# A change to a kernel

A Trainium2 kernel in Tile for eight cores. Each change is traced through the code before it is run; then its result is given, and at the end why.

## The inputs

From the reference program:

~~~python
D_MODEL = 1024
BATCH = 1
SEQ = 256
DEPTH = 2
HEAD_DIM = 64
RWKV_HEADS = (D_MODEL // 2) // HEAD_DIM
FOX_HEADS = (D_MODEL // 2) // HEAD_DIM
RWKV_WIDTH = RWKV_HEADS * HEAD_DIM
FOX_WIDTH = FOX_HEADS * HEAD_DIM
MIX_WIDTH = RWKV_WIDTH + FOX_WIDTH
DECAY_LORA = int(max(32, round(1.8 * RWKV_WIDTH ** 0.5 / 32) * 32))
AAA_LORA = int(max(32, round(1.8 * RWKV_WIDTH ** 0.5 / 32) * 32))
GATE_LORA = int(max(32, round(0.6 * RWKV_WIDTH ** 0.8 / 32) * 32))
RWKV_COLS = 3 * RWKV_WIDTH + DECAY_LORA + AAA_LORA + GATE_LORA
FOX_COLS = 3 * FOX_WIDTH + FOX_HEADS
IN_COLS = RWKV_COLS + FOX_COLS
FOX_BLOCK = 128
CONV_WIDTH = 31
D_FF = 2816
N_EXPERTS = 8
TOP_K = 2
D_FF_EXPERT = 3584
LN_EPS = 1e-5
GN_EPS = 64e-5
DEEPNORM_ALPHA = (2.0 * DEPTH) ** 0.25
DEEPNORM_BETA = (8.0 * DEPTH) ** -0.25
N_EVEN = (DEPTH + 1) // 2
N_ODD = DEPTH // 2
kernel_name = "hybrid_rwkv7_fox_conformer_moe_deepnorm"
~~~

The reference program's inputs, by name, type and shape, before any split over the cores:

~~~text
x: bfloat16 [1, 256, 1024]
mix_w_in: bfloat16 [1, 1024, 3240]
rwkv_mu: bfloat16 [1, 1696]
rwkv_w0: bfloat16 [1, 512]
rwkv_w_up: bfloat16 [1, 32, 512]
rwkv_a0: bfloat16 [1, 512]
rwkv_a_up: bfloat16 [1, 32, 512]
rwkv_g_up: bfloat16 [1, 96, 512]
rwkv_k_k: bfloat16 [1, 8, 64]
rwkv_k_a: bfloat16 [1, 8, 64]
rwkv_r_k: bfloat16 [1, 8, 64]
rwkv_gn_g: bfloat16 [1, 8, 64]
rwkv_gn_b: bfloat16 [1, 8, 64]
fox_b_f: bfloat16 [1, 8]
mix_w_out: bfloat16 [1, 1024, 1024]
mix_ln_g: bfloat16 [1, 1024]
mix_ln_b: bfloat16 [1, 1024]
ffn_w_gate: bfloat16 [1, 1024, 2816]
ffn_w_up: bfloat16 [1, 1024, 2816]
ffn_w_down: bfloat16 [1, 2816, 1024]
ffn_ln_g: bfloat16 [1, 1024]
ffn_ln_b: bfloat16 [1, 1024]
conv_w_pw1: bfloat16 [1, 1024, 2048]
conv_b_pw1: bfloat16 [1, 2048]
conv_w_dw: bfloat16 [1, 31, 1024]
conv_b_dw: bfloat16 [1, 1024]
conv_ln_g: bfloat16 [1, 1024]
conv_ln_b: bfloat16 [1, 1024]
conv_w_pw2: bfloat16 [1, 1024, 1024]
conv_b_pw2: bfloat16 [1, 1024]
conv_post_ln_g: bfloat16 [1, 1024]
conv_post_ln_b: bfloat16 [1, 1024]
moe_w_router: bfloat16 [1, 1024, 8]
moe_w_gate: bfloat16 [1, 8, 1024, 3584]
moe_w_up: bfloat16 [1, 8, 1024, 3584]
moe_w_down: bfloat16 [1, 8, 3584, 1024]
moe_ln_g: bfloat16 [1, 1024]
moe_ln_b: bfloat16 [1, 1024]
~~~

## The kernel

This version passes the check below. Parts that the changes do not touch are left out, as marked.

~~~python
import math
import numpy as np
import concourse.bass as bass
from concourse import mybir
F32 = mybir.dt.float32
BF16 = mybir.dt.bfloat16
F32R = mybir.dt.float32r
U32 = mybir.dt.uint32
ACT = mybir.ActivationFunctionType
ALU = mybir.AluOpType
AX = mybir.AxisListType
ALPHA = 4.0 ** 0.25
LN_EPS = 1e-5
GN_EPS = 64e-5
KAPPA = -math.exp(-0.5)
NB = 7
FFB = 512
def input_shard_spec():
    ax = ("core_a", "core_b", "hbm")
    return {
        "rwkv_w0": (None, ax),
        "rwkv_w_up": (None, None, ax),
# ... lines 23 to 46 left out
    def within(b):
        return (s // b) == (t // b)
# ... lines 49 to 70 left out
def kernel(tc, ins, outs):
# ... lines 72 to 77 left out
    NTB = tb_np.shape[1]
    NTF = tf_np.shape[1]
# ... lines 80 to 82 left out
    I = {k: v for k, v in ins.items()}
    big_cm = tc.sbuf_pool(name="big", bufs=1)
    big = big_cm.__enter__()
    ps_cm = tc.psum_pool(name="ps", bufs=8)
    psp = ps_cm.__enter__()
    cnt = [0]
    def ps(dt=F32):
        cnt[0] += 1
        n = 512 if dt == F32 else 1024
        return psp.tile([128, n], dt, name="ps%d" % cnt[0], tag="ps")
    BLK = 8192
    class Region:
        def __init__(self, base, size):
            self.base, self.size, self.cur = base, size, 0
        def tile(self, shape, dt, name):
            nb = int(np.prod(shape[1:])) * (2 if dt == BF16 else 4)
            nb = (nb + 31) // 32 * 32
            assert self.cur + nb <= self.size, (name, self.cur, nb, self.size)
            t = big.tile(list(shape), dt, name=name, offset=self.base + self.cur)
            self.cur += nb
            return t
        def reset(self, at=0):
            self.cur = at
    MW = 18 * BLK
# ... lines 107 to 109 left out
    PT = misc.tile
    TB = PT([128, NTB], BF16, "TB")
    TF = PT([128, NTF], F32, "TF")
    o = 0
    mk = {}
    TBO = {}
# ... lines 116 to 124 left out
    aI = [TB[:, o + 512:o + 640], TB[:, o + 640:o + 768]]
    identb = mk["ident"]
    identf, onesf, quarter = TF[:, 0:128], TF[:, 128:256], TF[:, 256:384]
    X3 = PT([128, 8, 256], BF16, "X3")
    E5 = PT([128, 2, 20], BF16, "E5")
    regZ = Region(misc.base + misc.cur, 28 * 512)
    misc.cur += 28 * 512
    ZT = regZ.tile
    D2 = [None, None]
    D2[1] = PT([128, 2, 1024], BF16, "D2b")
    d1 = [ZT([32, 8, 128], BF16, "d1a"), PT([32, 8, 128], BF16, "d1b")]
    pp = PT([128, 2, 1024], BF16, "pp")
    yall = PT([128, 2, 128], BF16, "yall")
    x_own = ZT([32, 1024], BF16, "x_own")
    lnq = PT([128, 9, 256], BF16, "lnq")
    pcol = PT([128, 60], BF16, "pcol")
    pc = PT([128, 60], F32, "pc")
    zeros = PT([128, 2], F32, "zeros")
    zq = PT([128, 256], F32, "zq")
# ... lines 144 to 148 left out
    wA = regE.tile([128, 8, 545], BF16, "wA")
    xs = regE.tile([128, 2, 1024], BF16, "xs")
    xT = regE.tile([128, 8, 256], BF16, "xT")
    w_out = regE.tile([128, 8, 1024], BF16, "w_out")
    fg = regE.tile([128, 8, 352], BF16, "fg")
    fu = regE.tile([128, 8, 352], BF16, "fu")
    fd = regE.tile([128, 3, 1024], BF16, "fd")
    x1T = regE.tile([128, 8, 8, 32], BF16, "x1T")
    D2[0] = misc.tile([128, 2, 1024], BF16, "D2a")
    RT = regC.tile
# ... lines 159 to 164 left out
    def col(c, p0, n, src, eng=None, w=1):
        (eng or nc.gpsimd).dma_start(out=pcol[p0:p0 + n, c:c + w], in_=src)
    def colv(src1d):
        return src1d.unsqueeze(1)
    def wseg(dst, src):
        return nc.sync.dma_start(out=wA[:, :, dst[0]:dst[1]], in_=src.rearrange("(c p) f -> p c f", p=128))
    mhalf = PT([128, 1], F32, "mhalf")
    nc.vector.memset(pcol[:], 0.0)
    nc.vector.memset(mhalf[:], -0.5)
    onesr = RT([64, 256], F32, "onesr")
    nc.vector.memset(onesr[:], 1.0)
# ... lines 176 to 192 left out
    with tc.issue_after(r_w.ins):
# ... lines 194 to 196 left out
        col(5, 0, 64, colv(I["rwkv_k_k"][0, 0, :]), nc.scalar)
        nc.scalar.dma_start(out=wA[:, :, 544:545], in_=win[0, :, bass.ds(pid_a + 3232, 1)].rearrange("(c p) f -> p c f", p=128))
    nc.sync.dma_start(out=TF[:], in_=tf_d[:, :])
    for q in range(2):
# ... lines 201 to 203 left out
    wseg((256, 352), win[0, :, 1600:1696])
    nc.gpsimd.dma_start(out=gnb[:, 0, :], in_=I["rwkv_gn_g"][0, :, :].broadcast_to([128, 64]))
    nc.gpsimd.dma_start(out=gnb[:, 1, :], in_=I["rwkv_gn_b"][0, :, :].broadcast_to([128, 64]))
    iot8 = PT([128, 8], F32, "iot8")
    nc.gpsimd.iota(iot8[:], [[1, 8]], base=0, channel_multiplier=0, allow_small_or_imprecise_dtypes=True)
# ... lines 209 to 222 left out
    for n, nm in enumerate(names):
        nc.sync.dma_start(out=lnq[:, n, :], in_=I[nm][0].rearrange("(j f) -> j f", j=4).unsqueeze(1).broadcast_to([4, 32, 256]))
    col2 = PT([128, 60], BF16, "pcol2")
    pc2 = PT([128, 60], F32, "pc2")
# ... lines 227 to 235 left out
    def gate(d, g):
        if g is not None:
            tc.add_manual_dep(d.ins, g.ins.name, mybir.DependencyInfo(mybir.DependencyClass.Sync, mybir.DependencyReason.DATA), reason="pace")
    blk = {}
    NSL = 15
    def load_blk(i, g=None):
        e, k = i // 3, i % 3
        off = (i % NSL) * BLK
        if k < 2:
            if k == 0:
                t = big.tile([128, 8, 896], BF16, name="blk%d" % i, offset=off)
# ... lines 247 to 250 left out
        else:
            t = big.tile([128, 4, 1024], BF16, name="blk%d" % i, offset=off)
            wd_ = I["moe_w_down"][0, e]
            gate(nc.sync.dma_start(out=t[:, 0:3, :], in_=wd_[64:448, :].rearrange("(c p) f -> p c f", p=128)), g)
            gate(nc.sync.dma_start(out=t[:, 3, :], in_=wd_[0:128, :]), g)
        blk[i] = t
    for i in range(3):
        load_blk(i)
    cc_cm = tc.collective(
        replica_groups=[list(range(8))],
        shared_outs=[d1[0][:], x1T[:], D2[0][:], d1[1][:], X3[:], D2[1][:]], sems=8)
    mm = nc.tensor.matmul
    tr = nc.tensor.transpose
    def transpose_x(src, dst, dve=False, q=False):
        for hc in range(2):
            for h in range(2):
                pt = ps(BF16)
                for c in range(4):
                    cc_ = hc * 4 + c
                    g_ = tr(pt[:, c * 128:(c + 1) * 128], tokcols(src, h, cc_) if q else src[:, h, cc_ * 128:(cc_ + 1) * 128], identb)
                o_ = dst[:, hc * 4:hc * 4 + 4, h * 128:(h + 1) * 128]
                i_ = pt[:, 0:512].rearrange("p (c t) -> p c t", c=4)
                if h == 0 or dve:
                    nc.vector.tensor_copy(o_, i_)
                else:
                    nc.scalar.copy(o_, i_)
        return g_
    identr = RT([128, 128], F32R, "identr")
    ones_r = RT([128, 64], F32R, "ones_r")
    def proj(c0, n, pout, po=0):
        for c in range(8):
            mm(pout[po:po + n, 0:256], wA[:, c, c0:c0 + n], xT[:, c, :], start=(c == 0), stop=(c == 7))
    dummy = RT([1, 1], F32, "dummy")
    omu = RT([128, 4], F32, "omu")
    hw = RT([128, 4], F32, "hw")
    kk2 = RT([64, 2], F32R, "kk2")
    cs = RT([64, 257], F32, "cs")
    zrow = ZT([1, 3, 256], F32, "zrow")
    vwa = RT([128, 256], F32, "vwa")
    kr = RT([128, 256], F32, "kr")
    wdad = RT([128, 256], BF16, "wdad")
    thw = RT([64, 256], F32, "thw")
    tha = RT([64, 256], F32, "tha")
    k0 = kr[0:64, :]
    sq = RT([64, 256], F32R, "sq")
    mb = RT([64, 6], F32, "mb")
    KH = KAPPA * 0.5
    Et = RT([64, 2, 129], F32, "Et")
    En = RT([64, 256], F32, "En")
    rn = RT([128, 2], F32, "rn")
    dg = RT([128, 2, 128], F32R, "dg")
    r0 = RT([64, 256], F32, "r0")
    kkn = RT([64, 256], F32, "kkn")
    uu = RT([64, 256], F32, "uu")
    k2 = RT([64, 256], F32, "k2")
    b2 = RT([64, 256], F32, "b2")
    KR = RT([64, 2, 2, 128], F32R, "KR")
    Bn = RT([64, 256], F32R, "Bn")
    Kk = RT([64, 256], F32R, "Kk")
    qk = ZT([64, 2, 256], BF16, "qk")
    V = nc.vector
    A_ = nc.scalar.activation
    def c2(ap):
        return ap.rearrange("p (c t) -> p c t", c=2)
    def pcc(a, b):
        V.tensor_copy(pc[:, a:b], pcol[:, a:b])
    def om(i):
        V.tensor_scalar(omu[:, i:i + 1], pc[:, i:i + 1], -1.0, 1.0, ALU.mult, ALU.add)
    def sh1(pg, n, ci, dst):
        return A_(dst[0:n, :], pg[0:n, 0:256], ACT.Identity, scale=omu[0:n, ci:ci + 1])
    def sh2(pg, n, ci, dst):
        return V.scalar_tensor_tensor(dst[0:n, 1:256], pg[0:n, 0:255], pc[0:n, ci:ci + 1], dst[0:n, 1:256], ALU.mult, ALU.add)
    def shift(pg, n, ci, dst):
        sh1(pg, n, ci, dst)
        return sh2(pg, n, ci, dst)
    early = tc.manual_schedule(engines={mybir.EngineType.PE, mybir.EngineType.DVE, mybir.EngineType.Activation, mybir.EngineType.Pool})
    early.__enter__()
    V.memset(cs[:, 0:1], 0.0)
    A_(dummy[:], mhalf[0:1, :], ACT.Exp)
    transpose_x(xs, xT, dve=True)
    pcc(1, 2)
    om(1)
    p2 = ps()
    proj(128, 128, p2)
    p1 = ps()
    proj(0, 128, p1)
    sh1(p2, 128, 1, vwa)
    pcc(3, 5)
    V.tensor_scalar(hw[0:64, 0:2], pc[0:64, 3:5], 0.5, None, ALU.mult)
    pcc(0, 1)
    om(0)
    sh2(p2, 128, 1, vwa)
    A_(wdad[64:96, :], vwa[64:96, :], ACT.Tanh)
    V.tensor_copy(wdad[96:128, :], vwa[96:128, :])
    pw = ps()
    mm(pw[0:64, 0:256], w_up[64:96, :], wdad[64:96, :], start=True, stop=True)
    pa = ps()
    mm(pa[0:64, 0:256], w_up[96:128, :], wdad[96:128, :], start=True, stop=True, tile_position=(96, 0))
    pcc(5, 6)
    V.tensor_tensor(kk2[:, 0:1], pc[0:64, 5:6], pc[0:64, 5:6], ALU.mult)
    V.tensor_tensor(kk2[:, 1:2], pc[0:64, 5:6], pc[0:64, 5:6], ALU.mult)
    pcc(26, 27)
    sh1(p1, 128, 0, kr)
    A_(thw[:], pw[0:64, 0:256], ACT.Tanh, scale=0.5, bias=hw[0:64, 0:1])
    A_(tha[:], pa[0:64, 0:256], ACT.Tanh, scale=0.5, bias=hw[0:64, 1:2])
    sh2(p1, 128, 0, kr)
    V.tensor_tensor(sq[:], k0, k0, ALU.mult)
    pss = ps()
    pF = ps()
    p4 = ps()
    for c in range(8):
        if c == 7:
            for i in range(2):
                mm(pss[:, 2 * i:2 * i + 2], sq[:, 128 * i:128 * i + 128], kk2[:], start=True, stop=True)
        mm(pF[0:1, 0:256], wA[:, c, 544:545], xT[:, c, :], start=(c == 0), stop=(c == 7))
    V.tensor_tensor_scan(cs[:, 1:257], onesr[:], thw[:], 0.0, ALU.add, ALU.add)
    V.tensor_scalar(rn[:], pss[:, 0:4:2], 1e-24, None, ALU.max)
    pow_i = nc.gpsimd.tensor_tensor(rn[:], rn[:], mhalf[:].broadcast_to([128, 2]), ALU.pow)
    mids = cs[:, 64:257:128]
    V.tensor_scalar(mb[:, 0:2], mids, -KH, None, ALU.mult)
    V.tensor_scalar(mb[:, 2:4], mids, KH, None, ALU.mult)
    V.tensor_scalar(mb[:, 4:5], cs[:, 192:193], cs[:, 64:65], KH, ALU.subtract, ALU.mult)
    nc.scalar.copy(r0[:], kr[64:128, :])
    for i in range(2):
        A_(En[:, 128 * i:128 * i + 128], cs[:, 128 * i + 1:128 * i + 129], ACT.Exp, scale=-KH, bias=mb[:, 2 + i:3 + i])
        A_(Et[:, i, :], cs[:, 128 * i:128 * i + 129], ACT.Exp, scale=KH, bias=mb[:, i:i + 1])
    A_(mb[:, 5:6], mb[:, 4:5], ACT.Exp)
    V.tensor_copy(identr[:], identf)
    V.tensor_copy(ones_r[:], onesf[:, 0:64])
    for i in range(2):
        V.tensor_scalar(dg[:, i, :], identf, rn[:, i:i + 1], None, ALU.mult)
    V.tensor_scalar(zrow[:, 0], pF[0:1, 0:256], pc[0:1, 26:27], None, ALU.add)
    A_(zrow[:, 1], zrow[:, 0], ACT.Abs)
    A_(zrow[:, 1], zrow[:, 1], ACT.Exp, scale=-1.0)
    A_(zrow[:, 1], zrow[:, 1], ACT.Ln, bias=1.0)
    A_(dummy[:], mhalf[0:1, :], ACT.Exp)
    V.tensor_tensor(KR[:, :, 1, :], c2(r0[:]), Et[:, :, 1:129], ALU.mult)
    pbc = ps()
    for c in range(8):
        if c == 7:
            mm(pbc[0:64, 0:256], ones_r[:], dg[:].rearrange("p a b -> p (a b)"), start=True, stop=True)
        mm(p4[:, 0:256], wA[:, c, 352:480], xT[:, c, :], start=(c == 0), stop=(c == 7))
    for _ in range(6):
        mm(pbc[64:128, 256:512], identb[:, 0:64], xT[:, 0, :], start=True, stop=True, tile_position=(0, 64), skip_group_check=True)
    V.scalar_tensor_tensor(kkn[:], k0, pc[0:64, 5:6], pbc[0:64, 0:256], ALU.mult, ALU.mult)
    V.scalar_tensor_tensor(b2[:], tha[:], 1.0, kkn[:], ALU.add, ALU.mult)
    V.scalar_tensor_tensor(Bn[:], b2[:], -0.5, En[:], ALU.mult, ALU.mult)
    V.tensor_tensor(KR[:, :, 0, :], c2(kkn[:]), Et[:, :, 0:128], ALU.mult)
    pM = [ps(), ps()]
    pB = [ps(), ps()]
    ch = [slice(0, 128), slice(128, 256)]
    fl = lambda ap: ap.rearrange("p a b -> p (a b)")
    for i in range(2):
        mm(pM[i][:, 128:256], KR[:, i, 0, :], Bn[:, ch[i]], start=True, stop=True)
        mm(pM[i][:, 0:128], Bn[:, ch[i]], KR[:, i, 0, :], start=True, stop=True)
    pcc(6, 8)
    pcc(2, 3)
    om(2)
    V.tensor_scalar(hw[0:64, 2:3], pc[0:64, 6:7], 0.5, None, ALU.mult)
    V.tensor_scalar(hw[0:64, 3:4], pc[0:64, 6:7], -0.5, 1.0, ALU.mult, ALU.add)
    nc.gpsimd.tensor_scalar(uu[:], tha[:], hw[0:64, 2:3], hw[0:64, 3:4], ALU.mult, ALU.add)
    nc.gpsimd.tensor_tensor(k2[:], k0, uu[:], ALU.mult)
    nc.gpsimd.tensor_tensor(Kk[:], k2[:], En[:], ALU.mult)
    def two(ap):
        return ap.rearrange("p (a t) -> p a t", a=2)
    ML = [[None] * 4 for _ in range(2)]
    LO = [[None] * 3 for _ in range(2)]
    for i in range(2):
        for l in range(4):
            ML[i][l] = RT([128, 2, 128], F32R, "ML%d_%d" % (i, l))
        for l in range(3):
            LO[i][l] = RT([128, 2, 128], F32R, "LO%d_%d" % (i, l))
    RT3 = Region(3 * BLK, 2 * BLK).tile
    PP = [[RT3([128, 2, 128], F32R, "PP%d_%d" % (i, l)) for l in range(2)] for i in range(2)]
    WV = [ML[0][0], ML[1][0]]
    A24 = RT3([128, 2, 2, 128], F32R, "A24")
    A3 = RT3([128, 2, 128], F32R, "A3")
    m16 = TB[:, TBO["u16"]:TBO["u16"] + 256].rearrange("p (a t) -> p a t", a=2)
    for i in range(2):
        nc.vector.tensor_tensor(ML[i][0][:], two(pM[i][:, 0:256]), m16, ALU.mult)
    early.__exit__(None, None, None)
    early = tc.manual_schedule(engines={mybir.EngineType.PE})
    early.__enter__()
    nc.scalar.activation(qk[:, 0], p4[0:64, 0:256], ACT.Copy, scale=0.125)
    nc.scalar.copy(qk[:, 1], p4[64:128, 0:256])
    rawM = [RT3([128, 256], F32, "rawM%d" % i) for i in range(2)]
    for i in range(2):
        nc.scalar.copy(rawM[i][:], pM[i][:, 0:256])
    for i in range(2):
        nc.gpsimd.tensor_tensor(PP[i][0][:], ML[i][0][:], identf.unsqueeze(1).broadcast_to([128, 2, 128]), ALU.add)
    def ev(i, o_, i_):
        if i == 0:
            nc.vector.tensor_copy(o_, i_)
        else:
            nc.scalar.copy(o_, i_)
    cur = [0, 0]
    def diag2(p):
        return p[:].rearrange("p (a t) -> p a t", a=4)[:, 0:4:3, :]
    def addP(i, lA, rA, lB, rB, last=False):
        pq = ps()
        old, new = PP[i][cur[i]], PP[i][1 - cur[i]]
        dv = i == 0
        mm(pq[:, 0:256], lA, rA, start=True, stop=dv, skip_group_check=True)
        if not dv:
            mm(pq[:, 0:256], identr[:], fl(old[:]), start=False, stop=True, skip_group_check=True)
        if not last:
            mm(pq[:, 256:512], lB, rB, start=True, stop=dv, skip_group_check=True)
            if not dv:
                mm(pq[:, 256:512], identr[:], fl(old[:]), start=False, stop=True, skip_group_check=True)
        src = pq[:, 0:128] if last else diag2(pq)
        d = new[:, 0, :] if last else new[:]
        o_ = old[:, 0, :] if last else old[:]
        if dv:
            nc.vector.tensor_tensor(d, src, o_, ALU.add)
        else:
            nc.scalar.copy(d, src)
        cur[i] = 1 - cur[i]
    def upd(i, ml):
        old = PP[i][cur[i]]
        addP(i, ml[:, 1, :], fl(old[:]), old[:, 0, :], fl(ml[:]))
    def sqr(i, lv):
        o_ = ML[i][lv]
        pm = ps()
        mm(pm[:, 0:256], o_[:, 1, :], fl(o_[:]), start=True, stop=True)
        mm(pm[:, 256:512], o_[:, 0, :], fl(o_[:]), start=True, stop=True)
        ev(i, ML[i][lv + 1][:], diag2(pm))
    def mW(i, l):
        old = PP[i][cur[i]]
        pm = ps()
        mm(pm[:, 0:256], LO[i][l][:, 1, :], fl(old[:]), start=True, stop=True)
        mm(pm[:, 256:512], LO[i][l][:, 0, :], fl(old[:]), start=True, stop=True)
        ev(i, WV[i][:], diag2(pm))
    def mP(i, l):
        old = PP[i][cur[i]]
        addP(i, old[:, 1, :], fl(WV[i][:]), old[:, 0, :], fl(WV[i][:]), last=(l == 2))
    fxs = [None, None]
    def fox1(h):
        n = 128 * (h + 1)
        pS2 = ps()
        qs = slice(128 * h, 128 * h + 128)
        mm(pS2[:, 0:256], qk[:, 0, qs], qk[:, 1, :], start=True, stop=False)
        mm(pS2[:, 128 * h:128 * h + 128], identb, mk["neg"], start=False, stop=False, skip_group_check=True)
        mm(pS2[:, 0:256], zr[:, 0, qs], zr[:, 2, :], start=False, stop=False)
        mm(pS2[:, 0:256], zr[:, 2, qs], zr[:, 1, :], start=False, stop=True)
        fs = ZT([128, 4], F32, "fs%d" % h)
        nc.vector.reduce_max(fs[:, 0:1], pS2[:, 0:n], axis=AX.X, negate=True)
        Pe = regE.tile([128, 256], BF16, "Pe%d" % h)
        nc.scalar.activation(Pe[:, 0:n], pS2[:, 0:n], ACT.Exp, bias=fs[:, 0:1], accum_out=fs[:, 1:2])
        nc.vector.reciprocal(fs[:, 2:3], fs[:, 1:2])
        fxs[h] = (n, fs, Pe)
    def fox2(h):
        n, fs, Pe = fxs[h]
        pT = ps(BF16)
        for kb in range(h + 1):
            tr(pT[:, 128 * kb:128 * kb + 128], Pe[:, 128 * kb:128 * kb + 128], identb)
        PeT = regE.tile([128, 256], BF16, "PeT%d" % h)
        nc.vector.tensor_copy(PeT[:, 0:n], pT[:, 0:n])
        fxs[h] = (n, fs, PeT)
    def fox3(h):
        n, fs, PeT = fxs[h]
        pO = ps()
        for kb in range(h + 1):
            mm(pO[:, 0:64], PeT[:, 128 * kb:128 * kb + 128], vf[:, kb, :], start=(kb == 0), stop=(kb == h))
        nc.vector.tensor_scalar(yall[:, h, 64:128], pO[:, 0:64], fs[:, 2:3], None, ALU.mult)
    for i in range(2):
        sqr(i, 0)
    p5 = ps()
    for h in range(2):
        for c in range(8):
            mm(p5[:, 64 * h:64 * h + 64], xT[:, c, 128 * h:128 * h + 128], wA[:, c, 480:544], start=(c == 0), stop=(c == 7))
    vf = ZT([128, 2, 64], BF16, "vf")
    nc.scalar.copy(vf[:].rearrange("p a b -> p (a b)"), p5[:, 0:128])
    for i in range(2):
        mm(pM[i][:, 256:384], Bn[:, ch[i]], KR[:, i, 1, :], start=True, stop=True)
        mm(pB[i][:, 0:256], Kk[:, ch[i]], fl(KR[:, i]), start=True, stop=True)
    if True:
        nc.vector.scalar_tensor_tensor(zrow[:, 2], zrow[:, 0], 0.0, zrow[:, 1], ALU.min, ALU.subtract)
    zr = ZT([1, 3, 256], F32R, "zr")
    nc.vector.tensor_scalar(zr[:, 2], onesr[0:1, :], 1.0, None, ALU.mult)
    nc.vector.tensor_tensor_scan(zr[:, 0], onesr[0:1, :], zrow[:, 2], 0.0, ALU.mult, ALU.add)
    nc.vector.tensor_scalar(zr[:, 1], zr[:, 0], -1.0, None, ALU.mult)
    for i in range(2):
        sqr(i, 1)
    for i in range(2):
        upd(i, ML[i][1])
    for l, b in enumerate((16, 32, 64)):
        m_ = TB[:, TBO["o%d" % b]:TBO["o%d" % b] + 256].rearrange("p (a t) -> p a t", a=2)
        for i in range(2):
            nc.gpsimd.tensor_tensor(LO[i][l][:], two(rawM[i][:]), m_, ALU.mult)
    pv = ps()
    for i in range(2):
        tr(pv[:, 64 * i:64 * i + 64], vwa[0:64, 128 * i:128 * i + 128], identf[0:64, 0:64])
    tr(pv[:, 128:192], Bn[:, 0:128].bitcast(F32), identf[0:64, 0:64])
    tr(pv[:, 192:256], Kk[:, 0:128].bitcast(F32), identf[0:64, 0:64])
    VBK = RT3([128, 4, 64], F32R, "VBK")
    nc.scalar.copy(VBK[:].rearrange("p a b -> p (a b)"), pv[:, 0:256])
    p3 = ps()
    proj(256, 96, p3)
    gd = ZT([96, 256], F32, "gd")
    shift(p3, 96, 2, gd)
    nc.scalar.activation(gd[:], gd[:], ACT.Tanh, scale=0.5)
    gdb = ZT([96, 256], BF16, "gdb")
    nc.gpsimd.tensor_scalar(gdb[:], gd[:], 0.5, 0.5, ALU.mult, ALU.add)
    rk = RT3([64, 256], F32, "rk")
    nc.gpsimd.tensor_tensor(rk[:], r0[:], k2[:], ALU.mult)
    for i in range(2):
        sqr(i, 2)
    for i in range(2):
        upd(i, ML[i][2])
    fox1(0)
    for i in range(2):
        nc.vector.tensor_tensor(fl(A24[:, i]), pB[i][:, 0:256], TB[:, 128:384], ALU.mult)
        nc.vector.tensor_tensor(A3[:, i, :], pM[i][:, 256:384], mk["upi"], ALU.mult)
    pS = ps()
    for i in range(2):
        mm(pS[:, i:i + 1], rk[:, 128 * i:128 * i + 128], pc[0:64, 7:8], start=True, stop=True)
    srk = RT3([128, 2], F32, "srk")
    nc.vector.tensor_copy(srk[:], pS[:, 0:2])
    pg = ps()
    for i in range(2):
        mm(pg[:, 64 * i:64 * i + 64], gdb[:, 128 * i:128 * i + 128], g_up[:], start=True, stop=True)
    gt = ZT([128, 2, 64], F32, "gt")
    nc.scalar.copy(gt[:].rearrange("p a b -> p (a b)"), pg[:, 0:128])
    G1 = RT3([128, 2, 64], F32, "G1")
    B1 = RT3([128, 2, 64], F32, "B1")
    nc.gpsimd.tensor_tensor(G1[:], gt[:], gnb[:, 0:1, :].broadcast_to([128, 2, 64]), ALU.mult)
    for i in range(2):
        nc.vector.scalar_tensor_tensor(B1[:, i, :], VBK[:, i, :].bitcast(F32), srk[:, i:i + 1], gnb[:, 1, :], ALU.mult, ALU.add)
    nc.gpsimd.tensor_tensor(B1[:], B1[:], gt[:], ALU.mult)
    for i in range(2):
        upd(i, ML[i][3])
    fox1(1)
    for i in range(2):
        mW(i, 0)
    U = RT3([128, 2, 64], F32R, "U")
    Xs = RT3([128, 2, 64], F32R, "Xs")
    px0 = ps()
    mm(px0[:, 0:64], A24[:, 0, 0, :], VBK[:, 0, :], start=True, stop=True)
    nc.vector.tensor_copy(Xs[:, 0, :], px0[:, 0:64])
    for i in range(2):
        mP(i, 0)
    fox2(0)
    for i in range(2):
        mW(i, 1)
    fox3(0)
    for i in range(2):
        mP(i, 1)
    fox2(1)
    for i in range(2):
        mW(i, 2)
    fox3(1)
    for i in range(2):
        mP(i, 2)
    S0 = RT3([64, 64], F32R, "S0")
    yw = RT3([128, 2, 64], F32, "yw")
    st6 = RT3([128, 2, 8], F32, "st6")
    for i in range(2):
        if i == 1:
            px = ps()
            mm(px[:, 0:64], A24[:, i, 0, :], VBK[:, i, :], start=True, stop=False)
            mm(px[:, 0:64], KR[:, i, 0, :], S0[:], start=False, stop=True)
            nc.vector.tensor_copy(Xs[:, i, :], px[:, 0:64])
        pu = ps()
        mm(pu[:, 0:64], PP[i][cur[i]][:, 0, :], Xs[:, i, :], start=True, stop=True)
        nc.vector.tensor_copy(U[:, i, :], pu[:, 0:64])
        if i == 0:
            pst = ps()
            mm(pst[0:64, 0:64], VBK[:, 3, :], VBK[:, 0, :], start=True, stop=False)
            mm(pst[0:64, 0:64], VBK[:, 2, :], U[:, 0, :], start=False, stop=True)
            nc.vector.tensor_scalar(S0[:], pst[0:64, 0:64], mb[:, 5:6], None, ALU.mult)
        py = ps()
        mm(py[:, 0:64], A24[:, i, 1, :], VBK[:, i, :], start=True, stop=False)
        if i == 1:
            mm(py[:, 0:64], KR[:, i, 1, :], S0[:], start=False, stop=False)
        mm(py[:, 0:64], A3[:, i], U[:, i, :], start=False, stop=True)
        nc.vector.bn_stats(st6[:, i, 0:6], py[:, 0:64])
        nc.vector.bn_aggr(st6[:, i, 6:8], st6[:, i, 0:6])
        nc.vector.tensor_scalar(st6[:, i, 7:8], st6[:, i, 7:8], GN_EPS, None, ALU.add)
        pw_i = nc.gpsimd.tensor_tensor(st6[:, i, 7:8], st6[:, i, 7:8], mhalf[:], ALU.pow)
        nc.vector.scalar_tensor_tensor(yw[:, i, :], py[:, 0:64], st6[:, i, 6:7], G1[:, i, :], ALU.subtract, ALU.mult)
        e0 = nc.vector.scalar_tensor_tensor(yall[:, i, 0:64], yw[:, i, :], st6[:, i, 7:8], B1[:, i, :], ALU.mult, ALU.add)
    early.__exit__(None, None, None)
    cc = cc_cm.__enter__()
    S_ = cc.sems
    def exchange(k, dst, src, **kw):
        inc = cc.remote_dma_broadcast_einops(dst, src, remote_sem=S_[k], **kw)
        cc.wait_inc(S_[k], inc, acquire=[dst])
    exchange(0, d1[0][:], yall[:], rearrange="R (S p) h f -> S (h p) R f")
    row_g = [None]
    def warm(n):
        junk = ps()
        for _ in range(n):
            mm(junk[:], identb, TB[:, 0:512], start=True, stop=True)
    msch = tc.manual_schedule(engines={mybir.EngineType.PE})
    msch.__enter__()
    def row_to_T(src, name):
        pt = ps(BF16)
        for c in range(8):
            row_g[0] = tr(pt[:, 32 * c:32 * c + 32], src[:, 128 * c:128 * c + 128] if len(src.shape) == 2 else src[:, c, :], identb[0:32, 0:32])
        return pt
    def resid_q(first=False, bias=None):
        pz = ps()
        for a in range(2):
            if first:
                for j in range(4):
                    mm(pz[32 * j:32 * j + 32, 0:256], aI[a][0:32, 0:32], x_own[:, 256 * j:256 * j + 256], start=(a == 0), stop=False, tile_position=(0, 32 * j), skip_group_check=True)
            else:
                mm(pz[:, 0:256], aI[a], xq[:], start=(a == 0), stop=False, skip_group_check=True)
        if bias is not None:
            mm(pz[:, 0:256], identb, lnq[:, bias, :], start=False, stop=False, skip_group_check=True)
        return pz
    def dense_q(pz, lT, w):
        for c in range(8):
            for j in range(4):
                mm(pz[32 * j:32 * j + 32, 0:256], lT[:, 32 * c:32 * c + 32], w[:, c, 256 * j:256 * j + 256],
                   start=False, stop=(c == 7), tile_position=(0, 32 * j), skip_group_check=True)
    def ln_q(pz, gi, bi, w=(0, 0)):
        if w[0]:
            warm(w[0])
        g = nc.vector.bn_stats(sm[:, 0:6], pz[:, 0:256])
        nc.vector.bn_aggr(sm[:, 6:8], sm[:, 0:6])
        nc.vector.scalar_tensor_tensor(sm[:, 7:8], sm[:, 6:7], sm[:, 6:7], sm[:, 7:8], ALU.mult, ALU.add)
        pst = ps()
        mm(pst[:, 0:2], quarter, sm[:, 6:8], start=True, stop=True)
# ... lines 675 to 677 left out
        nc.vector.tensor_tensor(sm[:, 10:11], sm[:, 8:9], sm[:, 8:9], ALU.mult)
        v_ = nc.vector.tensor_scalar(sm[:, 11:12], sm[:, 9:10], sm[:, 10:11], LN_EPS, ALU.subtract, ALU.add)
        nc.gpsimd.tensor_tensor(sm[:, 12:13], sm[:, 11:12], mhalf[:], ALU.pow)
        with tc.issue_after(v_.ins):
            nc.vector.scalar_tensor_tensor(zq2[:], pz[:, 0:256], sm[:, 8:9], lnq[:, gi, :], ALU.subtract, ALU.mult)
        nc.vector.scalar_tensor_tensor(xq[:], zq2[:], sm[:, 12:13], lnq[:, bi, :], ALU.mult, ALU.add)
        return g
    def gather(k, X):
        exchange(k, X, xq[:], repeat="R (x p) f -> S (R p) x f", sizes={"x": 8})
    xqT = PT([128, 256], BF16, "xqT")
    def xq_T():
        ptx = ps(BF16)
        for c in range(2):
            tr(ptx[:, 0:256].rearrange("p (j c t) -> p c j t", j=4, c=2)[:, c], xq[:, 128 * c:128 * c + 128], identb)
        return nc.vector.tensor_copy(xqT[:], ptx[:, 0:256])
    def gather_T(k, XT):
        g = xq_T()
        exchange(k, XT, xqT[:], repeat="R p f -> S p R f")
        if k == 3:
            warm(7)
        return g
    def rhp(ap):
        return ap.rearrange("n (r h p) -> n r h p", r=8, h=2)
    def hrp(ap):
        return ap.rearrange("n (h r p) -> n r h p", r=8, h=2)
    def tokcols(X, h, c):
        return X[:, 2 * (c // 2) + h, 128 * (c % 2):128 * (c % 2) + 128]
# ... lines 705 to 720 left out
    for j in range(31):
        nc.scalar.activation(diag[:, j, :], identb, ACT.Copy, scale=pc2[:, 18 + j:19 + j])
    nc.vector.tensor_copy(aT[:], pt[:, 0:256])
    dense_q(pz, aT, w_out)
    ln_q(pz, 0, 1)
    g1_ = gather_T(1, x1T[:].rearrange("p r c t -> p r (c t)"))
    hT = regE.tile([128, 3, 256], BF16, "hTf")
    sg = regE.tile([128, 2, 256], F32, "sgf")
# ... lines 729 to 740 left out
    for t in range(3):
        for h in range(2):
            for q in range(2):
# ... lines 744 to 746 left out
                if t == 2:
                    if q == 0:
                        g2_ = nc.vector.tensor_copy(pp[:, h, 0:512], pd[:])
                    else:
                        nc.scalar.copy(pp[:, h, 512:1024], pd[:])
    exchange(2, D2[0][:], pp[:], rearrange="R (S p) h f -> S (R p) h f")
    def sum_q(D):
        pz = resid_q()
        for h in range(2):
            for j in range(4):
                row_g[0] = mm(pz[32 * j:32 * j + 32, 0:256], sel[h], D[:, h, 256 * j:256 * j + 256], start=False, stop=(h == 1), tile_position=(0, 32 * j), skip_group_check=True)
        return pz
    pz = sum_q(D2[0])
    load_blk(7, g2_)
    msch.__exit__(None, None, None)
    cc_cm.__exit__(None, None, None)
    cc_cm = tc.collective(replica_groups=[list(range(8))], shared_outs=[x2T[:], d1[1][:], X3[:], D2[1][:], D2[0][:], E5[:]], sems=6)
    cc = cc_cm.__enter__()
    S_ = [None] * 3 + list(cc.sems)
    msch = tc.manual_schedule(engines={mybir.EngineType.PE})
    msch.__enter__()
    load_blk(8, ln_q(pz, 2, 3, (2, 4)))
    g3_ = gather_T(3, x2T[:].rearrange("p r c t -> p r (c t)"))
# ... lines 770 to 778 left out
    nc.vector.memset(hp[:, 0:32], 0.0)
    nc.scalar.activation(hrp(zq[:]), rhp(pcg[:, 0:256]), ACT.Tanh, scale=0.5, bias=hb[:, 1:2])
    nc.vector.tensor_scalar(hrp(zq2[:]), rhp(pca[:, 0:256]), 0.5, hb[:, 0:1], ALU.mult, ALU.add)
    nc.vector.scalar_tensor_tensor(hp[:, 32:288], zq[:], 1.0, zq2[:], ALU.add, ALU.mult)
    for h in range(2):
        pc_ = ps()
# ... lines 785 to 795 left out
    nc.vector.bn_aggr(sm[0:32, 28:30], sm[0:32, 16:28])
    nc.vector.tensor_scalar(sm[0:32, 29:30], sm[0:32, 29:30], LN_EPS, None, ALU.add)
    nc.gpsimd.tensor_tensor(sm[0:32, 30:31], sm[0:32, 29:30], mhalf[0:32, :], ALU.pow)
    nc.vector.tensor_scalar(cn[:], dd, sm[0:32, 28:29], sm[0:32, 30:31], ALU.subtract, ALU.mult)
    pz = resid_q(bias=4)
    pt = row_to_T(cn, "cn")
    aT2 = PT([128, 256], BF16, "aT2")
    for c in range(8):
        nc.scalar.activation(aT2[:, 32 * c:32 * c + 32], pt[:, 32 * c:32 * c + 32], ACT.Silu, scale=pc2[:, 2 + c:3 + c], bias=pc2[:, 10 + c:11 + c])
    dense_q(pz, aT2, pw2)
    ln_q(pz, 5, 6)
# ... lines 807 to 818 left out
    nc.vector.tensor_copy(rf[:], ri[:, 0:2])
    nc.vector.tensor_tensor(own5[:, 0:16].rearrange("p (k e) -> p k e", k=2), iot8[0:32, :].unsqueeze(1).broadcast_to([32, 2, 8]), rf[:].unsqueeze(2).broadcast_to([32, 2, 8]), ALU.is_equal)
    nc.vector.tensor_tensor(dl[:], rt[:, 0:1], rt[:, 1:2], ALU.subtract)
    nc.vector.tensor_copy(own5[:, 16:17], dl[:])
# ... lines 823 to 825 left out
    warm(4)
    msch.__exit__(None, None, None)
    CR = {e: [e.to_reg(v) for v in (1, 2, 256)] for e in (nc.tensor, nc.vector, nc.scalar)}
    regS = Region(15 * BLK, 3 * BLK)
# ... lines 830 to 833 left out
    nc.gpsimd.memset(base[:], 0.0)
    cnti = PT([1, 2, 8], mybir.dt.int32, "cnti")
    me = E5[:, :, 0:16].rearrange("p h (k e) -> p h k e", k=2)
    mb16 = PT([128, 2, 8], BF16, "mb16")
    nc.vector.tensor_tensor(mb16[:], me[:, :, 0, :], me[:, :, 1, :], ALU.add)
    for i in (13, 14):
        load_blk(i, g5_)
# ... lines 841 to 847 left out
    nc.vector.tensor_scalar(cnti[:, 0, :], pct[0:1, 0:8], 1.0, None, ALU.max)
    nc.vector.tensor_tensor_scan(base[:, 1:9], onesf[:, 0:8], pct[:, 0:8], 0.0, ALU.mult, ALU.add)
    nc.vector.tensor_copy(cnti[:, 1, :], base[0:1, 0:8])
    posm = PT([128, 2, 8], F32, "posm")
    nc.vector.scalar_tensor_tensor(posm[:], ppos[:, 0:16].rearrange("p (h e) -> p h e", h=2), 1.0, mb16[:], ALU.add, ALU.mult)
    Pd = regS.tile([128, 4, 2, 256], BF16, "Pd")
    xgs = [regS.tile([128, 8, 256], BF16, "xg%d" % q) for q in range(2)]
    yT = regS.tile([128, 8, 768], BF16, "yT")
    regZ.reset()
    hms = [ZT([128, 4, 256], BF16, "hm%d" % q) for q in range(2)]
    sgs = ZT([128, 4, 256], BF16, "sg2")
    ups = ZT([128, 4, 256], BF16, "up2")
    PdT = ZT([128, 4, 256], BF16, "PdT")
    ysts = [PT([128, 8, 256], BF16, "yst%d" % q) for q in range(2)]
    for q in range(2):
        with tc.issue_after(pw_i.ins):
            nc.gpsimd.memset(ysts[q][:], 0.0)
    Pg = [ZT([128, 2, 512], BF16, "Pg%d" % k) for k in range(2)]
    nc.gpsimd.memset(sgs[:], 0.0)
    nc.gpsimd.memset(ups[:], 0.0)
    for q in range(2):
        nc.gpsimd.memset(hms[q][64:128, 3, :], 0.0)
    SR = {}
    ci = cnti[:].rearrange("p a e -> p (a e)")
    BS = {}
    def shapes(e, et):
        _, vals = nc.values_load_multi_w_load_instructions(ci, [et], min_val=0, max_val=512, skip_runtime_bounds_check_because="counts and their prefix sums are at most 512")
        for x in range(8):
            BS[e, x] = (vals[x], vals[8 + x])
    def shape_of(x):
        for e in (nc.tensor, nc.scalar, nc.vector):
            c1, c2, c256 = CR[e]
            n = BS[e, x][0]
            rs = [e.shape_register(4 * x + q) for q in range(2)]
            e.move_shape(rs, [[(c1, n)], [(c1, n), (c256, c2)]])
            SR[e, x] = rs
    BP = []
    def dy(e, x, ap, k=0):
        return ap.shape_from_register(SR[e, x][k])
    def disp_mask(x):
        for h in range(2):
            nc.vector.tensor_scalar(Pd[:, x % 4, h, :], iotab[:], posm[:, h, x:x + 1], None, ALU.is_equal)
    def disp_T():
        for j in range(4):
            pt = ps()
            for h in range(2):
                for k in range(2):
                    mm(pt[:, 128 * h:128 * h + 128], Pg[k][:, h, 128 * j:128 * j + 128], identb, start=(k == 0), stop=(k == 1))
            nc.scalar.copy(PdT[:, j, :], pt[:, 0:256])
    def disp(x):
        shape_of(x)
        xg = xgs[x % 2]
        for cp in range(4):
# ... lines 901 to 908 left out
            else:
                nc.scalar.activation(dy(nc.scalar, x, o_, 1), dy(nc.scalar, x, i_, 1), ACT.Copy)
    evl = [None]
    def gup(x):
        xg, hm = xgs[x % 2], hms[x % 2]
        gu = blk[3 * x]
        def tile_(po, w):
            for c in range(8):
                mm(dy(nc.tensor, x, po), w(c), dy(nc.tensor, x, xg[:, c, :]), start=(c == 0), stop=(c == 7))
        def silu(o_, i_, k=0):
            nc.scalar.activation(dy(nc.scalar, x, o_, k), dy(nc.scalar, x, i_, k), ACT.Silu)
        def win(k):
            return lambda c: gu[:, c, 128 * k:128 * k + 128]
# ... lines 922 to 924 left out
        A, B = two(bA[:]), two(bB[:])
# ... lines 926 to 941 left out
    def down(x):
        hm, wd, yst = hms[x % 2], blk[3 * x + 2], ysts[x % 2]
        for cp in range(4):
# ... lines 945 to 953 left out
            else:
                nc.scalar.activation(o_, i_, ACT.Copy)
                if x == 7:
                    evl[0] = nc.vector.tensor_copy(yT[:, 2 * cp - 2:2 * cp + 2, bass.ds(BS[nc.vector, x][1], 256)], yst[:, 2 * cp - 2:2 * cp + 2, :])
        if x < 6:
            nc.gpsimd.tensor_copy(yT[:, :, bass.ds(BP[0][x], 256)], yst[:])
        elif x == 6:
            nc.vector.tensor_copy(yT[:, :, bass.ds(BS[nc.vector, x][1], 256)], yst[:])
    msch = tc.manual_schedule(engines={mybir.EngineType.PE})
    msch.__enter__()
    shapes(nc.tensor, mybir.EngineType.PE)
    BP.append(nc.values_load_multi_w_load_instructions(cnti[:, 1, 0:7], [mybir.EngineType.Pool], min_val=0, max_val=512, skip_runtime_bounds_check_because="prefix sums of the counts are at most 512")[1])
    shapes(nc.scalar, mybir.EngineType.Activation)
    for x in range(3):
        disp_mask(x)
        if x == 1:
            shapes(nc.vector, mybir.EngineType.DVE)
    nc.vector.tensor_tensor(th[:, :, 0:1], E5[:, :, 16:17], E5[:, :, 17:18], ALU.add)
    nc.scalar.activation(th[:, :, 1:2], th[:, :, 0:1], ACT.Tanh, scale=0.5)
    nc.vector.tensor_scalar(gk[:, :, 0:1], th[:, :, 1:2], 0.5, 0.5, ALU.mult, ALU.add)
    nc.vector.tensor_scalar(gk[:, :, 1:2], th[:, :, 1:2], -0.5, 0.5, ALU.mult, ALU.add)
    gpos = PT([128, 2, 8], F32, "gpos")
    gs = PT([128, 2, 2], F32, "gs")
    nc.vector.tensor_tensor(gpos[:], ppos[:, 0:16].rearrange("p (h e) -> p h e", h=2), base[:, 0:8].unsqueeze(1).broadcast_to([128, 2, 8]), ALU.add)
    nc.vector.tensor_tensor(mg[:], me, gpos[:].unsqueeze(2).broadcast_to([128, 2, 2, 8]), ALU.mult)
    nc.vector.reduce_sum(gs[:].rearrange("p h k -> p (h k)"), mg[:].rearrange("p h k e -> p (h k) e"), axis=AX.X)
    disp(0)
# ... lines 981 to 999 left out
    ys = big.tile([128, 4, 1024], BF16, name="ys", offset=9 * BLK)
    def untr(j):
        for q in range(2):
            pt = ps(BF16)
            for c in range(4):
                tr(pt[:, 128 * c:128 * c + 128], yT[:, 4 * q + c, 128 * j:128 * j + 128], identb)
            if q == 0:
                nc.vector.tensor_copy(ys[:, j, 0:512], pt[:, 0:512])
            else:
                nc.scalar.copy(ys[:, j, 512:1024], pt[:, 0:512])
    warm(3)
    with tc.issue_after(evl[0].ins):
# ... lines 1012 to 1014 left out
    for j in range(4):
        for h in range(2):
            for q in range(2):
                c = cmb[2 * h + q]
                mm(c[:], PdT[:, j, 128 * h:128 * h + 128], ys[:, j, 512 * q:512 * q + 512], start=(j == 0), stop=(j == 3), skip_group_check=True)
                if j == 3:
                    if q == 0:
                        nc.vector.tensor_copy(pp[:, h, 0:512], c[:])
                    else:
                        nc.scalar.copy(pp[:, h, 512:1024], c[:])
        if j < 2:
            untr(j + 2)
    msch.__exit__(None, None, None)
    exchange(6, D2[1][:], pp[:], rearrange="R (S p) h f -> S (R p) h f")
    pz = sum_q(D2[1])
# ... lines 1030 to 1032 left out
    nc.sync.dma_start(out=out[0].rearrange("(h q) (j f) -> q j h f", h=2, j=4), in_=xf.rearrange("p (j h) f -> p j h f", h=2))
    cc_cm.__exit__(None, None, None)
    ps_cm.__exit__(None, None, None)
    big_cm.__exit__(None, None, None)
~~~

## The check

Each version is built for the chip and then run in the instruction-level simulator with its race detector on. The run must end, and the outputs must be finite and agree with the reference within bounds. A version can fail by a data race, a semaphore race, a deadlock, NaN or inf, wrong values, a read of memory that it has not written, or a refusal by the build. The simulator fills memory that was never written with NaN and refuses most reads of bytes that still belong to an earlier tile. Tile gives a tile its slot at its first write; tiles of one tag take their slots in the order in which the code first writes them, while other ready work may be reordered; a deadlock over slots is found when the kernel is built. The race detector takes semaphore waits and drains, with what follows from them, as order. Queue order serves between TensorE's matmuls and transposes, except in the row-tile case below; on another engine it does not order a compute instruction's write after an earlier compute instruction's read, whatever the distance. It also counts as data races, when nothing orders them, two engines on one PSUM bank and 32-partition quadrant, reads included; two matmuls from different row tiles of one tiling mode into one bank and quadrant; and two Pool instructions in which different Q7 cores both read or both write the same 16 partitions, the cores being counted from each operand's start partition. A wait on an engine's compute instruction covers its earlier compute instructions. Most reads of SBUF or PSUM bytes last written under another tensor's name are refused, padding included.

## Change 1, to the kernel above

~~~diff
--- before.py
+++ after.py
@@ -370,6 +370,12 @@
     V.tensor_scalar(mb[:, 0:2], mids, -KH, None, ALU.mult)
     V.tensor_scalar(mb[:, 2:4], mids, KH, None, ALU.mult)
     V.tensor_scalar(mb[:, 4:5], cs[:, 192:193], cs[:, 64:65], KH, ALU.subtract, ALU.mult)
+    pcc(6, 8)
+    V.tensor_scalar(hw[0:64, 2:3], pc[0:64, 6:7], 0.5, None, ALU.mult)
+    V.tensor_scalar(hw[0:64, 3:4], pc[0:64, 6:7], -0.5, 1.0, ALU.mult, ALU.add)
+    nc.gpsimd.tensor_scalar(uu[:], tha[:], hw[0:64, 2:3], hw[0:64, 3:4], ALU.mult, ALU.add)
+    nc.gpsimd.tensor_tensor(k2[:], k0, uu[:], ALU.mult)
+    nc.gpsimd.tensor_tensor(Kk[:], k2[:], En[:], ALU.mult)
     nc.scalar.copy(r0[:], kr[64:128, :])
     for i in range(2):
         A_(En[:, 128 * i:128 * i + 128], cs[:, 128 * i + 1:128 * i + 129], ACT.Exp, scale=-KH, bias=mb[:, 2 + i:3 + i])
@@ -382,35 +388,35 @@
     V.tensor_scalar(zrow[:, 0], pF[0:1, 0:256], pc[0:1, 26:27], None, ALU.add)
     A_(zrow[:, 1], zrow[:, 0], ACT.Abs)
     A_(zrow[:, 1], zrow[:, 1], ACT.Exp, scale=-1.0)
-    A_(zrow[:, 1], zrow[:, 1], ACT.Ln, bias=1.0)
-    A_(dummy[:], mhalf[0:1, :], ACT.Exp)
     V.tensor_tensor(KR[:, :, 1, :], c2(r0[:]), Et[:, :, 1:129], ALU.mult)
     pbc = ps()
     for c in range(8):
         if c == 7:
             mm(pbc[0:64, 0:256], ones_r[:], dg[:].rearrange("p a b -> p (a b)"), start=True, stop=True)
         mm(p4[:, 0:256], wA[:, c, 352:480], xT[:, c, :], start=(c == 0), stop=(c == 7))
-    for _ in range(6):
-        mm(pbc[64:128, 256:512], identb[:, 0:64], xT[:, 0, :], start=True, stop=True, tile_position=(0, 64), skip_group_check=True)
+    pM = [ps(), ps()]
+    pB = [ps(), ps()]
+    p53 = ps()
+    for h in range(2):
+        for c in range(8):
+            mm(p53[:, 64 * h:64 * h + 64], xT[:, c, 128 * h:128 * h + 128], wA[:, c, 480:544], start=(c == 0), stop=(c == 7), skip_group_check=True)
+    for c in range(8):
+        mm(p53[0:96, 256:512], wA[:, c, 256:352], xT[:, c, :], start=(c == 0), stop=(c == 7), skip_group_check=True)
+    for _ in range(8):
+        mm(pB[1][:, 0:512], identb, wA[:, 0, 0:512], start=True, stop=True)
+    nc.scalar.activation(qk[:, 0], p4[0:64, 0:256], ACT.Copy, scale=0.125)
+    nc.scalar.copy(qk[:, 1], p4[64:128, 0:256])
+    A_(zrow[:, 1], zrow[:, 1], ACT.Ln, bias=1.0)
+    A_(dummy[:], mhalf[0:1, :], ACT.Exp)
     V.scalar_tensor_tensor(kkn[:], k0, pc[0:64, 5:6], pbc[0:64, 0:256], ALU.mult, ALU.mult)
     V.scalar_tensor_tensor(b2[:], tha[:], 1.0, kkn[:], ALU.add, ALU.mult)
     V.scalar_tensor_tensor(Bn[:], b2[:], -0.5, En[:], ALU.mult, ALU.mult)
     V.tensor_tensor(KR[:, :, 0, :], c2(kkn[:]), Et[:, :, 0:128], ALU.mult)
-    pM = [ps(), ps()]
-    pB = [ps(), ps()]
     ch = [slice(0, 128), slice(128, 256)]
     fl = lambda ap: ap.rearrange("p a b -> p (a b)")
     for i in range(2):
         mm(pM[i][:, 128:256], KR[:, i, 0, :], Bn[:, ch[i]], start=True, stop=True)
         mm(pM[i][:, 0:128], Bn[:, ch[i]], KR[:, i, 0, :], start=True, stop=True)
-    pcc(6, 8)
-    pcc(2, 3)
-    om(2)
-    V.tensor_scalar(hw[0:64, 2:3], pc[0:64, 6:7], 0.5, None, ALU.mult)
-    V.tensor_scalar(hw[0:64, 3:4], pc[0:64, 6:7], -0.5, 1.0, ALU.mult, ALU.add)
-    nc.gpsimd.tensor_scalar(uu[:], tha[:], hw[0:64, 2:3], hw[0:64, 3:4], ALU.mult, ALU.add)
-    nc.gpsimd.tensor_tensor(k2[:], k0, uu[:], ALU.mult)
-    nc.gpsimd.tensor_tensor(Kk[:], k2[:], En[:], ALU.mult)
     def two(ap):
         return ap.rearrange("p (a t) -> p a t", a=2)
     ML = [[None] * 4 for _ in range(2)]
@@ -428,16 +434,7 @@
     m16 = TB[:, TBO["u16"]:TBO["u16"] + 256].rearrange("p (a t) -> p a t", a=2)
     for i in range(2):
         nc.vector.tensor_tensor(ML[i][0][:], two(pM[i][:, 0:256]), m16, ALU.mult)
-    early.__exit__(None, None, None)
-    early = tc.manual_schedule(engines={mybir.EngineType.PE})
-    early.__enter__()
-    nc.scalar.activation(qk[:, 0], p4[0:64, 0:256], ACT.Copy, scale=0.125)
-    nc.scalar.copy(qk[:, 1], p4[64:128, 0:256])
     rawM = [RT3([128, 256], F32, "rawM%d" % i) for i in range(2)]
-    for i in range(2):
-        nc.scalar.copy(rawM[i][:], pM[i][:, 0:256])
-    for i in range(2):
-        nc.gpsimd.tensor_tensor(PP[i][0][:], ML[i][0][:], identf.unsqueeze(1).broadcast_to([128, 2, 128]), ALU.add)
     def ev(i, o_, i_):
         if i == 0:
             nc.vector.tensor_copy(o_, i_)
@@ -514,12 +511,10 @@
         nc.vector.tensor_scalar(yall[:, h, 64:128], pO[:, 0:64], fs[:, 2:3], None, ALU.mult)
     for i in range(2):
         sqr(i, 0)
-    p5 = ps()
-    for h in range(2):
-        for c in range(8):
-            mm(p5[:, 64 * h:64 * h + 64], xT[:, c, 128 * h:128 * h + 128], wA[:, c, 480:544], start=(c == 0), stop=(c == 7))
-    vf = ZT([128, 2, 64], BF16, "vf")
-    nc.scalar.copy(vf[:].rearrange("p a b -> p (a b)"), p5[:, 0:128])
+    for i in range(2):
+        nc.scalar.copy(rawM[i][:], pM[i][:, 0:256])
+    for i in range(2):
+        nc.gpsimd.tensor_tensor(PP[i][0][:], ML[i][0][:], identf.unsqueeze(1).broadcast_to([128, 2, 128]), ALU.add)
     for i in range(2):
         mm(pM[i][:, 256:384], Bn[:, ch[i]], KR[:, i, 1, :], start=True, stop=True)
         mm(pB[i][:, 0:256], Kk[:, ch[i]], fl(KR[:, i]), start=True, stop=True)
@@ -528,7 +523,14 @@
     zr = ZT([1, 3, 256], F32R, "zr")
     nc.vector.tensor_scalar(zr[:, 2], onesr[0:1, :], 1.0, None, ALU.mult)
     nc.vector.tensor_tensor_scan(zr[:, 0], onesr[0:1, :], zrow[:, 2], 0.0, ALU.mult, ALU.add)
+    early.__exit__(None, None, None)
+    early = tc.manual_schedule(engines={mybir.EngineType.PE})
+    early.__enter__()
     nc.vector.tensor_scalar(zr[:, 1], zr[:, 0], -1.0, None, ALU.mult)
+    pcc(2, 3)
+    om(2)
+    vf = ZT([128, 2, 64], BF16, "vf")
+    nc.scalar.copy(vf[:].rearrange("p a b -> p (a b)"), p53[:, 0:128])
     for i in range(2):
         sqr(i, 1)
     for i in range(2):
@@ -544,10 +546,8 @@
     tr(pv[:, 192:256], Kk[:, 0:128].bitcast(F32), identf[0:64, 0:64])
     VBK = RT3([128, 4, 64], F32R, "VBK")
     nc.scalar.copy(VBK[:].rearrange("p a b -> p (a b)"), pv[:, 0:256])
-    p3 = ps()
-    proj(256, 96, p3)
     gd = ZT([96, 256], F32, "gd")
-    shift(p3, 96, 2, gd)
+    shift(p53[:, 256:512], 96, 2, gd)
     nc.scalar.activation(gd[:], gd[:], ACT.Tanh, scale=0.5)
     gdb = ZT([96, 256], BF16, "gdb")
     nc.gpsimd.tensor_scalar(gdb[:], gd[:], 0.5, 0.5, ALU.mult, ALU.add)
~~~

### Trace

1. The hunks in order.
 - Hunk 1 adds, after `mb[:, 4:5]`, `pcc(6, 8)`, the two `hw[0:64, 2:4]` lines, and three Pool instructions that write `uu`, `k2` and `Kk`.
 - Hunk 2 moves the `Ln` and the dummy `Exp` on ScalarE behind the two `qk` copies. It removes the six filler matmuls into `pbc[64:128, 256:512]`.
 - Hunk 2 also creates `pM` and `pB` earlier, adds `p53` (columns 0:64, 64:128, 256:512), and adds eight filler matmuls into `pB[1][:, 0:512]`. It removes the old place of the `hw`/`uu`/`k2`/`Kk` block and of `pcc(2, 3)`, `om(2)`.
 - Hunk 3 removes the first `early.__exit__`/`__enter__` pair, the `qk` copies, the `rawM` copies and the `PP` adds from their old place.
 - Hunk 4 removes `p5` and `vf` there, and puts the `rawM` copies and `PP` adds after `sqr(i, 0)`.
 - Hunk 5 puts the schedule switch after the `zr[:, 0]` scan, followed by `pcc(2, 3)`, `om(2)` and `vf` from `p53`.
 - Hunk 6 removes `p3`; `shift` now reads `p53[:, 256:512]`.

2. Hunk 1, the scalars. `pcc(6, 8)` writes `pc[:, 6:8]` from `pcol`, which `nc.vector.memset(pcol[:], 0.0)` fills far earlier; the column loads are partly left out, but they too precede this point. `hw[0:64, 2:3]` and `hw[0:64, 3:4]` read `pc[0:64, 6:7]` after that write. The columns differ from `hw[0:64, 0:2]`, which the two `Tanh` biases use. These inputs are written before their reads.

3. Hunk 1, Pool inputs one by one. `uu` reads `tha[:]`, written by `A_(tha[:], pa[0:64, 0:256], ACT.Tanh, ...)` above, and `hw` columns 2 and 3. `k2` reads `k0 = kr[0:64, :]`, completed by `sh2(p1, 128, 0, kr)` above, and `uu`. All operands are SBUF, so the rule that GpSimd cannot touch PSUM is kept. Both lines have proper producers.

4. Hunk 1, the third Pool line: `nc.gpsimd.tensor_tensor(Kk[:], k2[:], En[:], ALU.mult)`. Who has written `En`? It is made as `En = RT([64, 256], F32, "En")`. Its only writes are the loop lines `A_(En[:, 128 * i:128 * i + 128], cs[:, 128 * i + 1:128 * i + 129], ACT.Exp, ...)`. In the new text these stand after the added block: `Kk`, then `nc.scalar.copy(r0[:], ...)`, then the loop with `En` at i = 0 (columns 0 to 127) and i = 1 (columns 128 to 255). So at the `Kk` line no column of `En` has a writer. In the old text `Kk` stood after both trips.

5. Can the scheduler turn that order round? Dependencies come from the order in which instructions are traced. The read of `En` finds no earlier write, so no read-after-write edge exists. The later `Exp` gets a write-after-read edge on the Pool read, which makes `En` be written after `Kk` has read it. A deadlock from this edge? `Kk` waits on `k2`, `uu` and `hw`; `hw` waits on VectorE lines above; none of these waits on `En`. ScalarE waits for Pool and then goes on, so there is no cycle here. The order read-then-write is therefore fixed.

6. Could an earlier tile in the same bytes save the value? `En` has its own offset in its region and its own name. Bytes last written under another name are refused when read as `En`, and bytes never written hold NaN. Neither supplies the exponentials. The read covers all 64 × 256 elements, so it is a read of unwritten memory on every schedule.

7. Hunk 2, the `p53` bank. Columns 0:64 and 64:128 use partitions 0 to 127, and the third group uses partitions 0 to 95 at columns 256:512. Do two groups open at once lose sums? Each runs c = 0, 1 … 7 to its stop before the next starts. The Trainium skill says a first matmul clears the written bits over the bank and its quadrants, not the data. Finished columns 0:128 therefore keep their values.

8. Hunk 2, the fillers. `mm(pB[1][:, 0:512], identb, wA[:, 0, 0:512], ...)` reads columns 0 to 511 of chunk 0. The projections read 0:256, 352:480 and 480:544, and `wseg((256, 352), ...)` loads the rest, so those columns belong to weights already needed. The output is 512 fp32, one 2 KiB bank. `pB[1][:, 0:256]` is later rewritten with `start=True`, so filler values vanish.

9. PSUM slots. After `p4` and `pbc` are drained, five tiles stay held: `p53`, `pB[1]`, `pM[0]`, `pM[1]` and, once written, `pB[0]`. Three of the eight slots are left for `sqr`, `upd` and `pv`. `sqr(0, ...)` and `sqr(1, ...)` take two and are drained by `ev`, which needs no later matmul. Does `p53` hang on something late? `vf` and `shift` read it without waiting for TensorE work beyond it. No slot cycle is seen.

10. Hunks 2 and 3, ScalarE order. The `qk` copies read `p4` after its c = 7 matmul. `Ln` still follows the `Exp` on `zrow[:, 1]`, and `zrow[:, 2]` is formed later from it. VectorE and ScalarE both read `p53` in `shift`, as with `p3`; Tile serializes two engines on one bank. These close.

11. Hunks 4 to 6. `rawM` reads `pM[i][:, 0:256]` before the traced matmul into `pM[i][:, 256:384]`, so the same-bank pair is ordered by Tile. The `PP` adds still come before `upd(i, ML[i][1])`. `pcc(2, 3)` and `om(2)` come before `shift(p53[:, 256:512], 96, 2, gd)`. `vf` moves behind `zr` in region Z with the same set of tiles up to that point, so the total does not grow. `vf` is written before `fox3` uses it.

12. Weighing. The `p53` packing, slot count and moved copies close. The full `En` operand of `Kk` has no writer before it and is certain on every schedule, since the traced order itself fixes it. `Kk` goes into `pB` and `VBK`, so NaN in outputs would only be a consequence; the unwritten read comes first. The forecast is a refusal or failure for a read of memory that was never written under that name.

Verdict before the run: it reads memory that it has not written, or goes out of bounds (chance of passing: 3 in 100).

### Result

The version read memory that it had not written, or went out of bounds.

~~~text
concourse.bass_interp.WorkerFailure: Worker process crashed during simulation: 1 (exit code 1), 2 (exit code 1), 3 (exit code 1), 4 (exit code 1), 5 (exit code 1), 6 (exit code 1), 7 (exit code 1), 8 (exit code 1)
Worker 1 raised RuntimeError: Attempt to read data for sbuf tensor En_229 (id: 63) accessed memory that's uninitialized
(The other workers' errors are in this exception's `raised`, and on stderr.)
~~~

## Trying a fix

Step 4 of the trace found this fault: `En_229` in worker 1's message is the tile `En`, and the moved `Kk` line reads it before either `Exp` writes it. The repair moves that line behind the loop and leaves `uu` and `k2` early.

~~~diff
--- before.py
+++ after.py
@@ -376,9 +376,9 @@
     nc.gpsimd.tensor_scalar(uu[:], tha[:], hw[0:64, 2:3], hw[0:64, 3:4], ALU.mult, ALU.add)
     nc.gpsimd.tensor_tensor(k2[:], k0, uu[:], ALU.mult)
-    nc.gpsimd.tensor_tensor(Kk[:], k2[:], En[:], ALU.mult)
     nc.scalar.copy(r0[:], kr[64:128, :])
     for i in range(2):
         A_(En[:, 128 * i:128 * i + 128], cs[:, 128 * i + 1:128 * i + 129], ACT.Exp, scale=-KH, bias=mb[:, 2 + i:3 + i])
         A_(Et[:, i, :], cs[:, 128 * i:128 * i + 129], ACT.Exp, scale=KH, bias=mb[:, i:i + 1])
+    nc.gpsimd.tensor_tensor(Kk[:], k2[:], En[:], ALU.mult)
     A_(mb[:, 5:6], mb[:, 4:5], ACT.Exp)
     V.tensor_copy(identr[:], identf)
~~~

Both `Exp` trips now precede `Kk` in traced order, so its read waits for all 256 columns of `En`. No tile or byte is added. Pool's fixed order keeps `uu`, `k2`, `Kk`, and none feeds the `Exp` lines, so no cycle forms. PSUM peaks at six held tiles plus two `sqr` tiles at most. A fault in the `p53` packing or behind a left-out line could still have been hidden; a pass is likely. Chance of passing: 88 in 100.

The patched version passed the check.

The run confirms that the patch cures the fault: the read of `En` now waits for both `Exp` writes. The patched version was not run on a chip. It gives up only the place of `Kk` ahead of the `Exp` lines, which no order could keep; `Kk` still stands earlier than in the kernel before the change. The pass shows that the slots suffice, but not the forecast's peak, and no run tested the `p53` packing alone.

## Why change 1 failed

The deciding rule is that Tile takes dependencies from the traced order of accesses: a read waits only for writes traced before it, and a write traced later waits for the read. It follows from how Tile tracks accesses and from the order of the printed lines. Before the change `Kk` was traced after both trips of the loop, which protected it.

A chip would be harmed too (not run): `Kk` would multiply `k2` by whatever bytes lay in `En`, and `Kk` feeds the matmul into `pB` and the transpose into `pv`.

The trace in hindsight. The forecast was right, and by the real cause. Step 4 decided it; step 5 fixed the order, and step 6 ruled out that bytes left by an earlier tile could serve as `En`. The patched version keeps the `p53` packing, the fillers into `pB[1]` and the moved `qk`, `rawM` and `PP` lines, so its pass bears out the outcomes of steps 7 to 11 in the simulator. Step 8 said too much in "so filler values vanish": only columns 0:256 of `pB[1]` are rewritten, and the filler values left in columns 256:512 are harmless because no printed line reads them. Step 2 rested in part on left-out column loads.

To carry over. When a block of instructions is moved earlier, check each operand of every moved line for a write that now stands after it, because Tile orders a read only behind writes traced before it.
